# A change to a kernel

A Trainium2 kernel in raw Bass. Each change is traced through the code before it is run; then its result is given, and at the end why.

## The inputs

From the reference program:

~~~python
D_MODEL = 1024
BATCH = 1
SEQ = 256
DEPTH = 1
MEM_LEN = 256
MOBA_HEADS = 8
MOBA_HEAD_DIM = 64
MOBA_BLOCK = 256
MOBA_TOPK = 3
MOBA_Q_CHUNK = 32
RET_HEADS = 4
RET_QK_DIM = 128
RET_V_DIM = 128
RET_CHUNK = 128
ROPE_BASE = 10000.0
MEM_HEADS = 4
MEM_HEAD_DIM = 128
REL_BUCKETS = 32
REL_MAX_DIST = 2048
D_FF = 2816
CONV_WIDTH = 3
EPS = 1e-6
NEG_INF = -1e30
MOBA_W = MOBA_HEADS * MOBA_HEAD_DIM
RET_QK_W = RET_HEADS * RET_QK_DIM
RET_V_W = RET_HEADS * RET_V_DIM
MEM_W = MEM_HEADS * MEM_HEAD_DIM
IN_SIZES = (MOBA_W, MOBA_W, MOBA_W, RET_QK_W, RET_QK_W, RET_V_W, RET_V_W, MEM_W, D_MODEL, D_MODEL, D_MODEL)
IN_SPLIT_AT = tuple(int(s) for s in np.cumsum(IN_SIZES)[:-1])
D_IN = int(sum(IN_SIZES))
DEPTH_2 = 2
CHUNK = 64
RMS_EPS = 1e-6
M_HEADS = 4
M_HEAD_DIM = D_MODEL // 4
M_WIDTH = M_HEADS * M_HEAD_DIM
CONV_K = 4
P_GROUPS = 4
P_WINDOWS = (2, 4, 8, 16)
P_GROUP_DIM = D_MODEL // 4
P_WIDTH = P_GROUPS * P_GROUP_DIM
A_OUT_IN = M_WIDTH + P_WIDTH
C_HEADS = 8
def setup_inputs(seed=0):
    out = dict(first_inputs(seed))
    for name, value in second_inputs(seed + 1).items():
        if name != "x":
            out[name + "_2"] = value
    return out
def setup_inputs(seed=0):
    import zlib
    import numpy as np
    out = dict(_drawn_inputs(seed))
    spreads = {}
    factors = {'g_mix': 2.688,
     'ret_gn_gain': 5.795,
     'g_mem': 8.0,
     'g_ffn': 2.864,
     'conv_b': 2.73,
     'a_conv_b_2': 4.038,
     'a_head_norm_g_2': 7.662,
     'a_skip_2': 8.0,
     'c_norm_g_2': 8.0,
     'c_q_norm_g_2': 8.0,
     'c_kv_norm_g_2': 8.0,
     'c_qn_g_2': 8.0,
     'c_kn_g_2': 8.0}
    for name, (base, spread) in spreads.items():
        noise = np.random.default_rng([zlib.crc32(name.encode()), seed]).standard_normal(out[name].shape)
        drawn = base * np.exp(spread * noise) if base else spread * noise
        out[name] = jnp.asarray(drawn.astype(out[name].dtype))
    for name, factor in factors.items():
        out[name] = (out[name] * factor).astype(out[name].dtype)
    return out
~~~

## The kernel

This version passes the check below. Parts that the changes do not touch are left out, as marked.

~~~python
from contextlib import ExitStack
import numpy as np
import concourse.bass as bass
from concourse import mybir
F32 = mybir.dt.float32
F32R = mybir.dt.float32r
I32 = mybir.dt.int32
ALU = mybir.AluOpType
ACT = mybir.ActivationFunctionType
AX = mybir.AxisListType.X
P = 128
D = 1024
S = 256
T = S // P
# ... lines 15 to 22 left out
MOBA_H, RET_H, MEM_H, ML_H, MLA_H = 8, 4, 4, 4, 8
TRI = 384
# ... lines 25 to 36 left out
    at, first, chunks = 0, {}, []
    count = {"act": 0, "dve": 0, "res": 0}
# ... lines 39 to 79 left out
ML0 = p0("aout")
CQ_STEP = p0("ukv") + 1
SCALED = {"mem": 0, "mix": 1, "ckv": p0("cu") + 3, "cq": p0("ukv")}
RS = {"mem": 1, "mix": 2, "ml": 3, "mla": 4, "ckv": 5, "cq": 6}
HALF = {"mix": 0, "ml": 1, "mla": 2}
KT = {"wout": 0, "down": 1, "aout": 4}
RES = {"wout": 0, "down": 4, "aout": 8}
HS = {"ffn": 0, "final": 1, "ml": 2, "mla": 3}
TURNED_FROM = {"ffn": "wout", "ml": "down", "mla": "aout"}
SUMS = ["mem", "mix", "ffn", "final", "ml", "mla", "ckv", "cq"]
CU = {"ckv": (0, 256), "pe": (256, 320), "cq": (320, 704)}
CUW = (320, 384)
Z0 = p0("cz")
def piece_of(e):
    return Z0 + (e + 2) // 2
def head_at(n):
    for kind, start, count in (("moba", MOBA0, MOBA_H), ("ret", RET0, RET_H), ("mem", MEM0, MEM_H)):
# ... lines 97 to 104 stand in the diff
    return JOBS.index((kind, h))
SMAX = [j for j in range(len(JOBS)) if JOBS[j][0] != "ret"]
TURNED = [j for j in range(len(JOBS)) if JOBS[j][0] != "moba" or JOBS[j][1] % 2 == 0]
def program(nc, ins, out):
    ctx = ExitStack()
    with ctx:
        def sb(name, shape, dt=F32):
            return ctx.enter_context(nc.sbuf_tensor(name, shape, dt))
        def sem(name):
            return ctx.enter_context(nc.semaphore(name))
        def overlay(size, *groups):
            made = []
            for group in groups:
                with ExitStack() as own:
                    made.append([own.enter_context(nc.sbuf_tensor(*g)) for g in group])
            sb(f"overlay_{groups[0][0][0]}", [P, size // 4], F32)
            return made
        raw = sb("raw", [P, RING, PIECE])
        whi = sb("whi", [P, RING, PIECE], F32R)
        wlo = sb("wlo", [P, RING, PIECE], F32R)
# ... lines 125 to 142 left out
             ("xmhi", [P, KB, S], F32R), ("xmlo", [P, KB, S], F32R), ("zm", [P, KB, S], F32),
             ("xc", [P, KB, S], F32)],
            [("f1", [P, PIECE], F32), ("f2", [P, PIECE], F32), ("f3", [P, PIECE], F32),
             ("q_ml", [P, KB, S], F32), ("k_ml", [P, KB, S], F32)],
            [("f4", [P, PIECE], F32), ("f5", [P, PIECE], F32), ("f6", [P, PIECE], F32),
             ("xp", [P, T, D], F32), ("zp", [P, KB, S], F32)],
            [("cz", [P, T, D], F32), ("qn_c", [P, T, MLA_H, P], F32), ("qp_c", [P, T, MLA_H, 64], F32),
             ("kn_c", [P, T, MLA_H, P], F32), ("v_c", [P, T, MLA_H, P], F32), ("kpe", [P, T, MLA_H, 64], F32),
             ("cu", [P, T, 704], F32), ("cqhi", [P, 5, S], F32R), ("cqlo", [P, 5, S], F32R)],
            [("f7", [P, PIECE], F32), ("f8", [P, PIECE], F32), ("f9", [P, PIECE // 2], F32),
             ("f10", [P, PIECE], F32), ("f11", [P, PIECE], F32), ("f12", [P, PIECE // 2], F32),
             ("ohi", [P, MLA_H, S], F32R), ("olo", [P, MLA_H, S], F32R)])
        xres = sb("xres", [P, T, D])
        [[xn], [qk_t, prob]] = overlay(
            8192, [("xn", [P, T, D], F32)],
            [("qk_t", [P, 2, 512], F32), ("prob", [P, 2, 512], F32)])
        prob_t = sb("prob_t", [P, 2, 512])
# ... lines 160 to 166 stand in the diff
             ("csin", [P, T, 32], F32), ("ccos", [P, T, 32], F32), ("ang", [P, 2, T, 32], F32),
             ("kpr", [P, T, 64], F32)])
        ident = sb("ident", [P, P])
# ... lines 170 to 176 stand in the diff
        hs = sb("hs", [P, 4, T, 2])
        rrow = sb("rrow", [P, S])
        rs_a = sb("rs_a", [P, 2, 16])
        junk = sb("junk", [P, S])
        nmax = sb("nmax", [P, 4, T])
        psumr = sb("psumr", [P, 4, T])
        rsum = sb("rsum", [P, T])
        bn = sb("bn", [P, T, 6])
        mv = sb("mv", [P, T, 2])
        wgate = sb("wgate", [P, KB, 8])
        wghi = sb("wghi", [P, KB, 8], F32R)
        wglo = sb("wglo", [P, KB, 8], F32R)
        gcol = sb("gcol", [P, 2, T, 4])
        posi = sb("posi", [P, T], I32)
        posf = sb("posf", [P, T])
        kss = sb("kss", [P, 2, T, MLA_H])
# ... lines 193 to 199 stand in the diff
        A = [ctx.enter_context(nc.psum_tensor(f"head{i}", [P, 512], F32)) for i in range(4)]
        s_piece = [sem(f"piece_loaded{i}") for i in range(RING)]
        s_hi = sem("hi_ready")
        s_lo = sem("lo_ready")
        s_mm = sem("piece_multiplied")
        s_part = sem("chunk_in_piece_multiplied")
        s_emptied = {"act": sem("chunk_emptied_by_act"), "dve": sem("chunk_emptied_by_dve"),
                     "res": sem("residual_added")}
        s_res = s_emptied["res"]
        s_kt, s_hg, s_diag, s_rm, s_rrow, s_tap, s_tapx, s_zd = (sem(n) for n in (
            "first_tokens_multiplied", "final_gain_applied", "diagonal_ready", "row_multiplied", "row_tile_ready",
            "conv_taps_done", "xm_taps_done", "gated_by_tanh"))
        s_act = sem("act_own_order")
        s_dve = sem("dve_own_order")
        s_pool = sem("pool_own_order")
        s_x, s_par, s_mem, s_c1, s_c2, s_gfin, s_pos, s_rel = (sem(n) for n in (
            "x_loaded", "params_loaded", "mem_loaded", "consts1_loaded", "consts2_loaded",
            "gfin_loaded", "positions_loaded", "rel_loaded"))
        s_memt, s_xt, s_inhi, s_inlo, s_hi0, s_lo0 = (sem(n) for n in (
            "mem_columns_loaded", "x_columns_loaded", "inputs_hi", "inputs_lo", "first_half_hi", "first_half_lo"))
# ... lines 220 to 228 stand in the diff
        s_rot, s_ident, s_half = sem("rotated"), sem("ident_loaded"), sem("halves_ready")
        s_tanh, s_cv, s_gelu, s_h, s_hhi, s_hlo = (sem(n) for n in (
            "tanh_ready", "conv_last_tap", "gelu_ready", "ffn_hidden", "ffn_hidden_hi", "ffn_hidden_lo"))
        s_conv, s_fhi = sem("conv_ready"), sem("form_hi_ready")
        s_gh, s_gl, s_gm, s_gg, s_gt, s_gr, s_gx, s_gct, s_gcol = (sem(n) for n in (
            "gate_weights_hi", "gate_weights_lo", "gates_multiplied", "gates_scaled", "gates_shifted",
            "gate_rows", "gate_rows_act", "gate_cols_turned", "gate_cols"))
        s_xmlo, s_silu, s_xclo, s_mixm, s_mixhi, s_mixlo, s_yb, s_ybhi, s_yblo = (sem(n) for n in (
            "xm_lo", "xc_tanh", "xc_lo", "pool_mixed", "mix_hi", "mix_lo", "yb_ready", "yb_hi", "yb_lo"))
        s_mo, s_mw, s_mx, s_mp, s_mden, s_mss, s_mn, s_mt, s_mya, s_myhi, s_mylo = (sem(n) for n in (
            "ml_scored", "ml_w", "ml_exp", "ml_probs", "ml_denominator", "ml_squares", "ml_normed", "ml_turned",
            "ya_ready", "ya_hi", "ya_lo"))
        s_sin, s_ang = sem("sines_ready"), sem("angles_ready")
        s_csq, s_csqr, s_cpe, s_crk, s_ckpe, s_ckn = (sem(n) for n in (
            "mla_squared", "mla_squares_read", "mla_pe_ready", "mla_k_rstd", "mla_k_pe_ready", "mla_k_scaled"))
        s_rs = sem("rstd_ready")
        s_ot, s_ohi, s_olo, s_cz, s_co, s_out = (sem(n) for n in (
            "mla_o_turned", "mla_o_hi", "mla_o_lo", "mla_z_multiplied", "mla_out_multiplied", "out_ready"))
        s_lpt = sem("mla_pe_turned")
        s_lt, s_ltq, s_ltp, s_ls, s_lse, s_lx, s_lp, s_lpe, s_lo_, s_ln = (sem(n) for n in (
            "mla_turned", "mla_qk_copied", "mla_pe_copied", "mla_scored", "mla_biased", "mla_probs",
            "mla_probs_turned", "mla_probs_copied", "mla_weighed", "mla_done"))
        s_gat = sem("gate_weights_loaded")
        s_rc = sem("rotary_loaded")
        s_zero = sem("zeros_ready")
        s_hm = sem("ml_h_gated")
# ... lines 255 to 261 stand in the diff
        hc = lambda i: half[:, i:i + 1]
        def wait_chunk(eng, c):
            _, _, piece, part = CHUNKS[c]
            if part is None:
                eng.wait_ge(s_mm, piece + 1)
            else:
                eng.wait_ge(s_part, part)
        def chunk_free(eng, c):
            if c >= 0:
                eng.wait_ge(s_emptied[CHUNKS[c][0]], CHUNKS[c][1])
        def bank(c, t=0):
            return G[2 * (c % 2) + t]
        def fills(name):
            base, kb = TURN[name]
            return base, (kb + 1) // 2, kb
        DEST = {"ya": (x1hi, x1lo, 0),
                "yr": (x1hi, x1lo, 4), "ym": (x0hi, x0lo, 4), "merged": (x0hi, x0lo, 0),
                "ffn": (x1hi, x1lo, 0), "ml": (x0hi, x0lo, 0), "mla": (x0hi, x0lo, 0),
# ... lines 280 to 320 left out
        def _(sp):
# ... lines 322 to 334 left out
            with sp.Fori(1, rounds) as r:
                for j in range(RING):
                    sp.wait_ge(s_lo, r * RING + (j + 1 - RING))
                    sp.dma_start(raw[:, j, :], ins["weights"][bass.ds(r * RING + j, 1)]
# ... lines 339 to 349 left out
        def _(pe):
            mm = nc.tensor.matmul
            def passes(o, xh, xl, wh, wl, start, stop):
                mm(o, xh, wh, start=start, stop=False)
                mm(o, xh, wl, start=False, stop=False)
                return mm(o, xl, wh, start=False, stop=stop)
            def passes_t(o, xh, xl, wh, wl, start, stop):
                mm(o, wh, xh, start=start, stop=False)
                mm(o, wh, xl, start=False, stop=False)
                return mm(o, wl, xh, start=False, stop=stop)
# ... lines 360 to 379 left out
            def turn(name, which, ts=(0, 1)):
                base, n, kbs = fills(name)
                for i in which:
# ... lines 383 to 387 left out
                    if name == "ya":
                        pe.wait_ge(s_jn, job("moba", MOBA_H - 1) + 1)
# ... lines 390 to 413 left out
            def row_tile(n):
                pe.wait_ge(s_diag, n)
                for t in range(T):
                    i = mm(A[0][:, t * P:t * P + P], ones[:, :], junk[:, t * P:t * P + P], start=True, stop=True)
# ... lines 418 to 488 left out
                ws = slice(b * P + kb * 2 * P, b * P + kb * 2 * P + P)
                return passes_t(bank(c0("up") + n)[:, b * S:b * S + S], x1hi[:, kb, :], x1lo[:, kb, :],
                                whi[:, r, ws], wlo[:, r, ws], kb == 0 and b == 0, kb == KB - 1 and b == 1)
            def head_turn(p):
                if head_at(p) is None:
                    return
                kind, h = head_at(p)
                j = job(kind, h)
                if j not in TURNED:
                    return
                n = TURNED.index(j)
                if kind == "moba" and h == 0:
                    chunk_free(pe, c0("qkv") + 2)
                if kind == "ret" and h == 0:
                    pe.wait_ge(s_rot, 1)
                if kind == "mem" and h == 0:
                    chunk_free(pe, c0("qkv") + 7)
# ... lines 506 to 512 stand in the diff
                for i, s_ in enumerate((qs, ks)):
                    for t in range(T):
                        ins_ = nc.tensor.transpose(A[0][:, i * S + t * P:i * S + t * P + P],
                                                   tok[:, s_, t, c], ident[:, :])
                ins_.then_inc(s_jt, 1)
            def turned_buf(j):
                n = max(i for i, m in enumerate(TURNED) if m <= j)
                return n, qk_t[:, n % 2, :]
            def head_score(p):
                if head_at(p - 1) is None:
                    return
                kind, h = head_at(p - 1)
                j = job(kind, h)
                n, qk = turned_buf(j)
                pe.wait_ge(s_jte, n + 1)
                if j >= 1:
                    pe.wait_ge(s_jse, j)
                if kind == "moba":
                    rows_ = slice((h % 2) * 64, (h % 2) * 64 + 64)
                    mm(A[1][:, 0:P], qk[rows_, 0:P], qk[rows_, S:S + P], start=True, stop=True)
                    i = mm(A[1][:, P:P + S], qk[rows_, P:S], qk[rows_, S:2 * S], start=True, stop=True)
                elif kind == "ret":
                    mm(A[1][:, 0:S], qk[:, S:S + P], qk[:, 0:S], start=True, stop=True)
                    i = mm(A[1][:, S:S + P], qk[:, S + P:2 * S], qk[:, P:S], start=True, stop=True)
                else:
                    for t in range(T):
                        i = mm(A[1][:, t * S:t * S + S], qk[:, t * P:t * P + P], qk[:, S:2 * S],
# ... lines 540 to 557 left out
            def head_weigh(p):
                if head_at(p - 3) is None:
                    return
                kind, h = head_at(p - 3)
                j = job(kind, h)
                if j >= 1:
                    pe.wait_ge(s_jn, j)
                if kind == "ret":
                    pe.wait_ge(s_jse, j + 1)
                    chunk_free(pe, c0("qkv") + 5)
                    src = [(0, 0, 0), (1, 0, P), (1, 1, 2 * P)]
                    buf, vs, w = prob[:, j % 2, :], 5, P
                else:
                    pe.wait_ge(s_jpe, SMAX.index(j) + 1)
                    src = [(t, k, i * P) for i, (t, k, _) in enumerate(prob_blocks(kind))]
                    buf = prob_t[:, SMAX.index(j) % 2, :]
                    vs, w = (2, 64) if kind == "moba" else (9, P)
                for i, (t, k, col) in enumerate(src):
                    last = mm(A[3][:, t * P:t * P + w], buf[:, col:col + P],
# ... lines 577 to 590 stand in the diff
                    i = passes_t(A[1][0:8, 0:S], x0hi[:, kb, :], x0lo[:, kb, :],
                                 wghi[:, kb, :], wglo[:, kb, :], kb == 0, kb == KB - 1)
                i.then_inc(s_gm, 1)
            def gate_shift():
                pe.wait_ge(s_gg, 1)
                mm(A[1][0:4, S:2 * S], ident[0:8, 4:8], rows[0:8, 0, :], start=True, stop=True).then_inc(s_gt, 1)
            def gate_cols():
                pe.wait_ge(s_gx, 3)
                pe.wait_ge(s_gr, 2)
                for g, row in enumerate((1, 3)):
                    for t in range(T):
                        i = nc.tensor.transpose(A[1][:, (g * T + t) * 4:(g * T + t) * 4 + 4],
                                                rows[0:4, row, t * P:t * P + P], ident[0:4, 0:4])
                i.then_inc(s_gct, 1)
            def pool_mix(p):
                b = p - (p0("pool") - 3)
                if not 0 <= b < 4:
# ... lines 608 to 613 left out
                for j in range(2):
                    cb = 2 * b + j
                    for st in range(T):
                        i = mm(A[2 + b % 2][:, j * S:j * S + S], xp[:, st, cb * P:cb * P + P],
                               poolb[:, cb // 2, st, :], start=st == 0, stop=st == T - 1)
                i.then_inc(s_mixm, 1)
            def ml_weigh(h):
                pe.wait_ge(s_mp, h + 1)
                for t in range(T):
                    for i, st in enumerate(range(t + 1)):
                        col = t * P if st == 0 else S
                        mm(A[3][:, t * S:t * S + S], prob[:, h % 2, col:col + P],
                           v_ml[:, st, h * S:h * S + S], start=i == 0, stop=st == t)
                for t in range(T):
                    for i, st in enumerate(range(t + 1)):
                        col = t * P if st == 0 else S
                        last = mm(A[0][:, 400 + t:401 + t], prob[:, h % 2, col:col + P], ones[:, 0:1],
                                  start=i == 0, stop=st == t)
                return last
            def ml_score(h):
                chunk_free(pe, c0("wk") + h)
                for st in range(T):
                    o = A[1][:, 0:S] if st == 0 else A[1][:, S:S + P]
                    qs = slice(0, S) if st == 0 else slice(P, S)
                    for d in range(2):
                        i = mm(o, k_ml[:, 2 * h + d, st * P:st * P + P], q_ml[:, 2 * h + d, qs],
                               start=d == 0, stop=d == 1)
                return mm(A[0][:, 0:S], sel[0:4, h, :], rows[0:4, 2, :], start=True, stop=True)
# ... lines 642 to 695 left out
            def mla_score(h):
# ... lines 697 to 702 left out
                for t, (o, kw) in enumerate((((0), P), ((P), S))):
                    mm(A[1][:, o:o + kw], qk[:, t * P:t * P + P], qk[:, S:S + kw], start=True, stop=False)
                    i = mm(A[1][:, o:o + kw], pt[rows_, t * P:t * P + P], pt[rows_, S:S + kw],
# ... lines 706 to 717 left out
            def mla_weigh(h):
# ... lines 719 to 721 left out
                for i, (t, k) in enumerate(((0, 0), (1, 0), (1, 1))):
                    last = mm(A[3][:, t * P:t * P + P], prob_t[:, h % 2, i * P:i * P + P],
# ... lines 724 to 781 left out
                        mla_turn(e)
                    if e < 2:
                        mla_pe_turn(2 * e)
                        mla_pe_turn(2 * e + 1)
                    if e < 6:
                        z_unit(e)
                    else:
                        out_unit(e)
            def first_piece():
                for half in range(2):
                    pe.wait_ge(*((s_lo0, 1) if half == 0 else (s_lo, 1)))
                    for t in range(T):
                        ts = slice(t * P, t * P + P)
                        for kb in (2 * half, 2 * half + 1):
                            pe.wait_ge(s_inlo, kb // 2 + 1)
                            ws = slice(kb * 512, kb * 512 + 512)
                            i = passes(bank(0, t)[:, :], x1hi[:, kb, ts], x1lo[:, kb, ts], whi[:, 0, ws],
                                       wlo[:, 0, ws], kb == 0, False)
# ... lines 800 to 807 stand in the diff
                head_turn(p)
                ml_step(p)
                for name, which in turn_steps(p):
                    turn(name, which)
                if p == p0("xp") + 3:
                    row_tile(2)
                    gate_logits()
                if p == p0("xp") + 5:
                    gate_shift()
                if p == p0("xp") + 9:
                    gate_cols()
                pool_mix(p)
                for name, of in (("wout", "merged"), ("xp", "ml"), ("cu", "mla")):
                    if p == p0(name):
                        pe.wait_ge(s_tlo, fills(of)[0] + 2)
                    if p == p0(name) + 1:
                        turn(of, (2, 3))
                    if p == p0(name) + 2:
# ... lines 826 to 839 left out
                if name in CROSSED:
                    mid = {p0("wout") + 3: lambda: turn("ffn", (0, 1)),
                           p0("cu") + 3: lambda: turn("ckv", (0,))}.get(p)
# ... lines 843 to 935 left out
        def _(act):
            count = [0]
            def order(i):
                count[0] += 1
                i.then_inc(s_act, 1)
                act.wait_ge(s_act, count[0])
            def split(p):
# ... lines 943 to 947 left out
                nc.scalar.copy(whi[:, p % RING, :], raw[:, p % RING, :]).then_inc(s_hi, 1)
# ... lines 949 to 979 left out
            def row_copy(n):
                act.wait_ge(s_rm, n)
                nc.scalar.copy(rrow[:, :], A[0][:, 0:S]).then_inc(s_rrow, 1)
# ... lines 983 to 1043 left out
            def split_first():
                act.wait_ge(s_piece[0], 16)
                nc.scalar.copy(whi[:, 0, 0:D], raw[:, 0, 0:D]).then_inc(s_hi0, 1)
                nc.scalar.copy(whi[:, 0, D:PIECE], raw[:, 0, D:PIECE]).then_inc(s_hi, 1)
            def turn_hi(name, which):
                base, _, kbs = fills(name)
                hi, _, d0 = DEST[name]
                act.wait_ge(s_mm, FREE[name])
                for i in which:
                    if i == 2 and name in FREE_2:
                        act.wait_ge(s_mm, FREE_2[name])
                    act.wait_ge(s_turn, base + i + 1)
                    b, m = turn_bank(name, i), min(2, kbs - 2 * i)
                    if isinstance(gain(name, 0), float):
                        last = nc.scalar.activation(
                            hi[:, d0 + 2 * i:d0 + 2 * i + 2, :].rearrange("p k s -> p (k s)"), b[:, :],
                            ACT.Copy, scale=gain(name, 0))
                    else:
                        for j in range(m):
# ... lines 1063 to 1073 stand in the diff
                    n = SMAX.index(j)
                    w = len((0, 1, 2, 3) if JOBS[j][0] == "mem" else (0, 1, 2)) * P
                    act.wait_ge(s_jp, n + 1)
                    nc.scalar.copy(prob_t[:, n % 2, 0:w], A[2][:, 0:w]).then_inc(s_jpe, 1)
                if head_at(p - 1) and head_at(p - 1)[0] != "ret":
                    kind, h = head_at(p - 1)
                    j = job(kind, h)
                    n = SMAX.index(j)
                    act.wait_ge(s_jse, j + 1)
                    spans = ((0, S), (S, 2 * S)) if kind == "mem" else ((0, P), (P, TRI))
                    for t, (a, b) in enumerate(spans):
                        i = nc.scalar.activation(prob[:, j % 2, a:b], prob[:, j % 2, a:b], ACT.Exp,
                                                 bias=nmax[:, n % 4, t:t + 1], scale=1.0,
                                                 accum_out=psumr[:, n % 4, t:t + 1])
                    i.then_inc(s_jx, 1)
            def ml_act(p):
                e = p - ML0
                if 0 <= e < ML_H:
                    act.wait_ge(s_mw, e + 1)
                    w = prob_t[:, e % 2, :]
                    nc.scalar.activation(w[:, 0:S], w[:, 0:S], ACT.Exp, bias=gcol[:, 0, 0, e:e + 1], scale=1.0)
                    nc.scalar.activation(w[:, S:TRI], w[:, S:TRI], ACT.Exp,
                                         bias=gcol[:, 0, 1, e:e + 1], scale=1.0).then_inc(s_mx, 1)
# ... lines 1097 to 1106 left out
                for h in {3: (0,), 4: (1,), 5: (2, 3)}.get(e, ()):
# ... lines 1108 to 1127 left out
            def gates_act(p):
                q = p - p0("xp")
                if q == 6:
# ... lines 1131 to 1133 left out
                    nc.scalar.activation(rows[0:4, 0, :], rows[0:4, 0, :], ACT.Ln, bias=1.0).then_inc(s_gx, 1)
# ... lines 1135 to 1137 left out
                if q == 9:
                    act.wait_ge(s_gct, 1)
                    nc.scalar.copy(gcol[:, :, :, :].rearrange("p a t h -> p (a t h)"),
# ... lines 1141 to 1179 left out
            def mla_tail():
# ... lines 1181 to 1184 left out
                for e in range(14):
# ... lines 1186 to 1189 left out
                    if 2 <= e < MLA_H + 2:
                        act.wait_ge(s_lp, e - 1)
                        nc.scalar.copy(prob_t[:, e % 2, 0:TRI], A[2][:, 0:TRI]).then_inc(s_lpe, 1)
                    if e in (2, 6):
                        z_tanh((e - 2) // 4)
                    if 1 <= e < MLA_H + 1:
                        h = e - 1
                        act.wait_ge(s_lse, h + 1)
                        for t, (a, b) in enumerate(((0, P), (P, TRI))):
                            i = nc.scalar.activation(prob[:, h % 2, a:b], prob[:, h % 2, a:b], ACT.Exp,
                                                     bias=nmax[:, h % 4, t:t + 1], scale=1.0,
                                                     accum_out=psumr[:, h % 4, t:t + 1])
                        i.then_inc(s_lx, 1)
                    if e < 2:
                        for k in (2 * e, 2 * e + 1):
                            act.wait_ge(s_lpt, k + 1)
                            nc.scalar.copy(pe_q[:, k, :], A[3 - k % 2][:, :]).then_inc(s_ltp, 1)
                    k_scale(e + 2)
            def empty(p, late):
                for c, (owner, number, end, part) in enumerate(CHUNKS):
# ... lines 1210 to 1221 left out
                    if name in ("memkv", "qkv", "z"):
# ... lines 1223 to 1235 left out
                        if name == "z" and n == 4:
                            act.wait_ge(s_jo, MOBA_H)
# ... lines 1238 to 1244 left out
                    elif name == "up":
# ... lines 1246 to 1249 left out
                        for b in range(2):
                            blk = kind * FB + 2 * i + b
                            o = nc.scalar.activation(buf[:, b, :], u_up[:, n % 2, b, :], ACT.Identity,
                                                     bias=pcol("conv_b", blk), scale=pcol("conv_w", 88 + blk))
                        o.then_inc(s_cv, 1)
                    elif name == "xm":
                        for b in range(2):
                            blk = 2 * n + b
                            nc.scalar.activation(xc[:, blk, :], prob[:, n % 2, b * S:b * S + S], ACT.Identity,
                                                 bias=pcol("a_conv_b", blk), scale=pcol("a_conv_w", 24 + blk))
                        nc.scalar.copy(xmhi[:, 2 * n:2 * n + 2, :].rearrange("p k s -> p (k s)"),
# ... lines 1261 to 1280 left out
                    elif name == "wv":
                        for t in range(T):
                            done = nc.scalar.copy(v_ml[:, t, n * 512:n * 512 + 512], bank(c, t)[:, :])
# ... lines 1284 to 1309 left out
                                                        ACT.Copy, scale=rs_col("ckv", t))
                    if owner == "act":
                        done.then_inc(s_emptied["act"], 1)
            act.wait_ge(s_par, 16)
            input_hi("mem", (0, 1))
            act.dma_start(relb[0:32, :], ins["rel_bias"]).then_inc(s_rel, 16)
            act.dma_start(onehot[:, :], ins["onehot"]).then_inc(s_c1, 16)
            split_first()
            act.dma_start(xres[:, :, :].rearrange("p t d -> p (t d)"), ins["x"]).then_inc(s_x, 16)
            act.dma_start(decay[:, :, :].rearrange("p h n -> p (h n)"), ins["decay"]).then_inc(s_c1, 16)
            act.dma_start(rcos[:, :, :].rearrange("p t n -> p (t n)"), ins["rcos"]).then_inc(s_rc, 16)
            act.dma_start(rsin[:, :, :].rearrange("p t n -> p (t n)"), ins["rsin"]).then_inc(s_rc, 16)
            act.dma_start(wgate[:, :, :].rearrange("p k g -> p (k g)"), ins["wgate"]).then_inc(s_gat, 16)
            act.dma_start(posi[:, :], ins["positions"]).then_inc(s_pos, 16)
            input_hi("mem", (2, 3))
            split(1)
            for p in range(Z0):
# ... lines 1327 to 1334 stand in the diff
                if p == 2:
                    input_hi("mix", range(4))
                if p == 20:
                    act.wait_ge(s_gat, 16)
                    nc.scalar.copy(wghi[:, :, :], wgate[:, :, :]).then_inc(s_gh, 1)
                if p == p0("aout") + 4:
                    mla_angles()
                boundary(p)
                for name, step in SCALED.items():
                    if step == p:
                        squares(name)
                for name, which in turn_steps(p):
                    turn_hi(name, which)
                if p == p0("up"):
                    act.dma_start(gfin[:, :], ins["gfin"]).then_inc(s_gfin, 16)
                    for dst, src in ((poolb[:, :, :, :].rearrange("p g t s -> p (g t s)"), "poolb"),
                                     (mtri[:, :], "mtri"), (mmla[:, :], "mmla"), (invf[:, :], "invf"),
# ... lines 1352 to 1355 left out
                if 3 < i < 25 and i % 2 == 0:
                    act.wait_ge(s_h, (i - 2) // 2)
                    k = i - 4
                    nc.scalar.copy(hthi[:, k:k + 2, :], ubuf[:, (k // 2) % 2, :, :]).then_inc(s_hhi, 1)
# ... lines 1360 to 1363 left out
                if p0("pool") - 3 <= p <= p0("pool"):
                    b = p - (p0("pool") - 3)
                    act.wait_ge(s_mixm, b + 1)
                    nc.scalar.copy(x1hi[:, 2 * b:2 * b + 2, :].rearrange("p k s -> p (k s)"),
                                   A[2 + b % 2][:, :]).then_inc(s_mixhi, 1)
                if p == p0("pool") + 1:
                    for g in range(4):
                        chunk_free(act, c0("pool") + g)
                        nc.scalar.copy(ybhi[:, 2 * g:2 * g + 2, :].rearrange("p k s -> p (k s)"),
# ... lines 1373 to 1380 left out
        def _(dve):
            V = nc.vector
            count = [0]
            def order(i):
                count[0] += 1
                i.then_inc(s_dve, 1)
                dve.wait_ge(s_dve, count[0])
# ... lines 1388 to 1575 left out
            def head_dve(p):
# ... lines 1577 to 1596 left out
                                        ALU.mult).then_inc(s_jn, 1)
                    else:
                        n = SMAX.index(j)
                        order(V.reciprocal(rsum[:, :], psumr[:, n % 4, :]))
                        s_, w = (0, 64) if kind == "moba" else (7, P)
                        for t in range(T):
                            i = V.tensor_scalar(tok[:, s_, t, h * w:h * w + w], A[3][:, t * P:t * P + w],
                                                rsum[:, t:t + 1], None, ALU.mult)
                        i.then_inc(s_jn, 1)
                if head_at(p - 1):
                    kind, h = head_at(p - 1)
                    j = job(kind, h)
                    pr = prob[:, j % 2, :]
                    dve.wait_ge(s_js, j + 1)
                    if kind == "ret":
                        V.tensor_tensor(pr[:, 0:TRI], A[1][:, 0:TRI], decay[:, h, :], ALU.mult).then_inc(s_jse, 1)
                    else:
# ... lines 1614 to 1620 stand in the diff
                                                         ALU.mult, ALU.add))
                            spans = ((0, P), (P, TRI))
                        else:
                            order(V.tensor_scalar(pr, A[1][:, :], P ** -0.5, None, ALU.mult))
                            spans = ((0, S), (S, 2 * S))
                        for t, (a, b) in enumerate(spans):
                            i = V.tensor_reduce(nmax[:, n % 4, t:t + 1], pr[:, a:b], AX, ALU.max, negate=True)
                        i.then_inc(s_jse, 1)
                if head_at(p) and job(*head_at(p)) in TURNED:
                    n = TURNED.index(job(*head_at(p)))
                    dve.wait_ge(s_jt, n + 1)
                    V.tensor_copy(qk_t[:, n % 2, :], A[0][:, :]).then_inc(s_jte, 1)
            def gates_dve(p):
                q = p - p0("xp")
                if q == 4:
                    dve.wait_ge(s_gm, 1)
                    dve.wait_ge(s_rrow, 2)
# ... lines 1638 to 1656 left out
            def ml_dve(p):
# ... lines 1658 to 1662 left out
                if 0 <= e < ML_H:
                    w = prob_t[:, e % 2, :]
                    V.tensor_tensor(w[:, 0:S], A[0][:, 0:S], mtri[:, :], ALU.add)
                    V.tensor_tensor(w[:, S:TRI], A[0][:, P:S], mtri[:, 0:P], ALU.add).then_inc(s_mw, 1)
# ... lines 1667 to 1671 left out
                if 0 <= e < ML_H:
                    dve.wait_ge(s_mx, e + 1)
                    V.tensor_tensor(prob[:, e % 2, 0:TRI], A[1][:, 0:TRI], prob_t[:, e % 2, 0:TRI],
# ... lines 1675 to 1739 left out
            def mla_pe_k():
# ... lines 1741 to 1747 left out
                order(V.tensor_tensor(kpr[:, :, :], cu[:, :, a_:b_],
                                      par[:, kp:kp + 64].unsqueeze(1).broadcast_to([P, T, 64]), ALU.mult))
# ... lines 1750 to 1757 left out
            def mla_k():
# ... lines 1759 to 1768 left out
                for t in range(T):
                    r = rqk[:, 1, t, :].unsqueeze(2)
                    i = V.tensor_tensor(kpe[:, t, :, :], kpr[:, t, :].unsqueeze(1).broadcast_to([P, MLA_H, 64]),
                                        r.broadcast_to([P, MLA_H, 64]), ALU.mult)
# ... lines 1773 to 1795 left out
            def mla_bias(h):
                pr = prob[:, h % 2, :]
                dve.wait_ge(s_ls, h + 1)
                for t, (a, b) in enumerate(((0, P), (P, TRI))):
# ... lines 1800 to 1802 left out
                for t, (a, b) in enumerate(((0, P), (P, TRI))):
# ... lines 1804 to 1852 left out
            def empty(p):
                for c, (owner, number, end, part) in enumerate(CHUNKS):
# ... lines 1855 to 1875 left out
                    elif name in ("up", "xm", "zp", "zm"):
# ... lines 1877 to 1884 left out
                        i = V.tensor_tensor(dst, bank(c)[:, :].rearrange("p (b s) -> p b s", b=2),
                                            rrow[:, :].unsqueeze(1).broadcast_to([P, 2, S]), ALU.mult)
# ... lines 1887 to 1930 left out
                    b = p - (p0("pool") - 3)
                    dve.wait_ge(s_mixhi, b + 1)
                    V.tensor_tensor(x1lo[:, 2 * b:2 * b + 2, :].rearrange("p k s -> p (k s)"),
                                    A[2 + b % 2][:, :],
                                    x1hi[:, 2 * b:2 * b + 2, :].rearrange("p k s -> p (k s)").bitcast(F32),
                                    ALU.subtract).then_inc(s_mixlo, 1)
                if p == p0("ukv"):
                    mla_pe_k()
                if p == p0("uq") + 2:
                    mla_q_pe()
                empty(p)
            mla_tail()
        @block.gpsimd
        def _(pool):
            Q = nc.gpsimd
            count = [0]
            def order(i):
# ... lines 1948 to 1973 stand in the diff
                for t in range(T):
                    v = tok[:, s_, t, :].rearrange("p (h d) -> p h d", h=RET_H)
                    a, b = v[:, :, 0:64], v[:, :, 64:128]
                    cos = rcos[:, t, :].unsqueeze(1).broadcast_to([P, RET_H, 64])
                    sin = rsin[:, t, :].unsqueeze(1).broadcast_to([P, RET_H, 64])
                    tmp = tok[:, 12, :, :].rearrange("p t (n h d) -> p (t n) h d", n=2, h=RET_H)
                    Q.tensor_tensor(tmp[:, 0], a, cos, ALU.mult)
                    Q.tensor_tensor(tmp[:, 1], b, sin, ALU.mult)
                    Q.tensor_tensor(tmp[:, 2], a, sin, ALU.mult)
                    order(Q.tensor_tensor(tmp[:, 3], b, cos, ALU.mult))
                    Q.tensor_tensor(a, tmp[:, 0], tmp[:, 1], ALU.subtract)
                    order(Q.tensor_tensor(b, tmp[:, 2], tmp[:, 3], ALU.add))
            Q.memset(junk[:, :], 0.0).then_inc(s_rot, 1)
            for i in range(11):
                u = ubuf[:, i % 2, :, :]
                pool.wait_ge(s_gelu, i + 1)
                pool.wait_ge(s_tap, 2 * i + 2)
                Q.tensor_tensor(u, gbuf[:, i % 2, :, :], u, ALU.mult).then_inc(s_h, 1)
                pool.wait_ge(s_hhi, i + 1)
                Q.tensor_tensor(htlo[:, 2 * i:2 * i + 2, :], u, hthi[:, 2 * i:2 * i + 2, :].bitcast(F32),
                                ALU.subtract).then_inc(s_hlo, 1)
            Q.memset(rows[0:4, 4, :], 0.0).then_inc(s_zero, 1)
            for g in range(4):
                pool.wait_ge(s_ybhi, g + 1)
                k = slice(2 * g, 2 * g + 2)
                Q.tensor_tensor(yblo[:, k, :].rearrange("p k s -> p (k s)"), ybt[:, g, :],
# ... lines 2000 to 2002 left out
            for blk in range(KB):
                i = Q.tensor_scalar(xc[:, blk, :], xc[:, blk, :], hc(12 + blk), None, ALU.mult)
# ... lines 2005 to 2008 left out
            for t in range(T):
                v = qpe[:, t, :, :]
                order(Q.tensor_tensor(v, qp_c[:, t, :, :],
                                      par[:, qp:qp + 64].unsqueeze(1).broadcast_to([P, MLA_H, 64]), ALU.mult))
                a, b = v[:, :, 0:32], v[:, :, 32:64]
                cos = ccos[:, t, :].unsqueeze(1).broadcast_to([P, MLA_H, 32])
                sin = csin[:, t, :].unsqueeze(1).broadcast_to([P, MLA_H, 32])
                tmp = pe_t[:, :, :].rearrange("p a (n h d) -> p (a n) h d", n=2, h=MLA_H)
                Q.tensor_tensor(tmp[:, 0], a, cos, ALU.mult)
                Q.tensor_tensor(tmp[:, 1], b, sin, ALU.mult)
                Q.tensor_tensor(tmp[:, 2], a, sin, ALU.mult)
                order(Q.tensor_tensor(tmp[:, 3], b, cos, ALU.mult))
                Q.tensor_tensor(a, tmp[:, 0], tmp[:, 1], ALU.subtract)
                i = Q.tensor_tensor(b, tmp[:, 2], tmp[:, 3], ALU.add)
# ... lines 2023 to 2028 left out
def constants():
    f = lambda a: np.ascontiguousarray(a, dtype=np.float32)
    i = np.arange(P)
    onehot = np.zeros((P, TRI), np.float32)
    d = 255 - np.arange(TRI)
    for j in range(TRI):
        if d[j] >= 0:
            onehot[rel_buckets(d[j:j + 1])[0], j] = 1.0
        else:
            onehot[32, j] = NEG
# ... lines 2039 to 2059 left out
    return {"ident": f(np.eye(P)), "onehot": onehot, "decay": f(dec.reshape(P, -1)),
            "rcos": f(to_tiles(np.cos(ang))), "rsin": f(to_tiles(np.sin(ang))),
# ... lines 2062 to 2140 left out
def kernel(**inputs):
# ... lines 2142 to 2147 left out
    ins = {n: nc.dram_tensor(f"in_{n}", v.shape, mybir.dt.from_np(v.dtype), kind="ExternalInput").ap()
           for n, v in arrays.items()}
    out = nc.dram_tensor("out_x", (S, D), F32, kind="ExternalOutput").ap()
# ... lines 2151 to 2153 left out
~~~

## The check

Each version is built for the chip and then run in the instruction-level simulator with its race detector on. The run must end, and the outputs must be finite and agree with the reference within bounds. A version can fail by a data race, a semaphore race, a deadlock, NaN or inf, wrong values, a read of memory that it has not written, or a refusal by the build. The simulator fills memory that was never written with NaN and refuses most reads of bytes that still belong to an earlier tile.

## Change 1, to the kernel above

~~~diff
--- before.py
+++ after.py
@@ -97,8 +97,7 @@
         if start <= n < start + count:
             return kind, n - start
     return None
-def rel_heads(n):
-    return {9: (6, 7)}.get(n, (n - 3,) if 3 <= n < 9 else ())
+REL_STEP = 3
 LATE_SPLIT = (p0("up"), p0("xp") - 1, p0("xp"), p0("xp") + 1, p0("cu") - 1, p0("cu"), p0("cu") + 1)
 JOBS = [head_at(n) for n in range(MOBA0, MEM0 + MEM_H)]
 def job(kind, h):
@@ -160,7 +159,7 @@
         [[bias, decay, rcos, rsin, onehot, brows], [poolb, mtri, mmla, invf, sel, rows, csin, ccos, ang, kpr]] = overlay(
             8192 + RET_H * TRI * 4 + 1024 + 3 * TRI * 4,
             [("bias", [P, MOBA_H, S], F32), ("decay", [P, RET_H, TRI], F32), ("rcos", [P, T, 64], F32),
-             ("rsin", [P, T, 64], F32), ("onehot", [P, TRI], F32), ("brows", [P, 2, TRI], F32)],
+             ("rsin", [P, T, 64], F32), ("onehot", [P, TRI], F32), ("brows", [P, TRI], F32)],
             [("poolb", [P, 4, T, S], F32), ("mtri", [P, S], F32), ("mmla", [P, TRI], F32),
              ("invf", [P, 32], F32), ("sel", [P, ML_H, P], F32),
              ("rows", [8, 5, S], F32),
@@ -170,7 +169,7 @@
         par = sb("par", [P, NPAR])
         half = sb("half", [P, 20])
         relb = sb("relb", [P, MOBA_H])
-        relw = sb("relw", [P, 2, P])
+        ones = sb("ones", [P, P])
         stats = sb("stats", [P, 32])
         rstd = sb("rstd", [P, 32])
         hrstd = sb("hrstd", [P, 3, T])
@@ -193,7 +192,6 @@
         qss = sb("qss", [P, T, MLA_H])
         kpss = sb("kpss", [P, T])
         rqk = sb("rqk", [P, 2, T, MLA_H])
-        ones = relw[:, 0, :]
         hm = [qk_t[:, i, :].rearrange("p (t d) -> p t d", t=T) for i in range(2)]
         ybt = om[:, :, :].rearrange("p t (n s) -> p (t n) s", s=512)
         G = [ctx.enter_context(nc.psum_tensor(f"gemm{i}", [P, 512], F32)) for i in range(4)]
@@ -220,9 +218,8 @@
         s_memt = [s_memt, sem("mem_columns_loaded_2")]
         s_ss, s_turn, s_thi, s_tlo = (sem(n) for n in (
             "squares_summed", "turned", "turned_hi", "turned_lo"))
-        s_rb, s_rbw, s_rbs, s_bias = (sem(n) for n in (
-            "rel_rows", "rel_lhs", "rel_rows_copied", "bias_loaded"))
-        s_rbd = [sem(f"rel_rows_stored{i}") for i in range(2)]
+        s_rb, s_rbs, s_rbd, s_bias = (sem(n) for n in (
+            "rel_rows", "rel_rows_copied", "rel_rows_stored", "bias_loaded"))
         s_jt, s_jte, s_js, s_jse, s_jx, s_jp, s_jpe, s_jo, s_jn = (sem(n) for n in (
             "head_turned", "head_turned_copied", "head_scored", "scores_biased", "probs_ready",
             "probs_turned", "probs_turned_copied", "head_weighed", "head_done"))
@@ -255,7 +252,8 @@
         s_mskip = sem("ml_skip_scaled")
         s_memset = sem("memset")
         s_store = sem("out_stored")
-        scratch = nc.dram_tensor("bias_rows", (MOBA_H, P * TRI), F32, kind="Internal").ap()
+        rows_out = nc.dram_tensor("bias_rows", (MOBA_H, TRI), F32, kind="Internal").ap()
+        skewed = bass.AP(tensor=rows_out.tensor, offset=P - 1, ap=[[-1, P], [TRI, MOBA_H], [1, S]])
         def pcol(name, i=0):
             a = PCOL[name][0] + i
             return par[:, a:a + 1]
@@ -506,7 +504,7 @@
                 if n >= 1:
                     pe.wait_ge(s_jte, n)
                 else:
-                    pe.wait_ge(s_rbs, MOBA_H)
+                    pe.wait_ge(s_rbs, 1)
                     pe.wait_ge(s_ident, 16)
                 qs, ks = {"moba": (0, 1), "ret": (3, 4), "mem": (7, 8)}[kind]
                 c = slice((h // 2 if kind == "moba" else h) * P, (h // 2 if kind == "moba" else h) * P + P)
@@ -577,14 +575,11 @@
                               tok[:, vs, k, h * w:h * w + w],
                               start=k == 0, stop=i + 1 == len(src) or src[i + 1][0] != t)
                 last.then_inc(s_jo, 1)
-            def rel_rows(h):
-                pe.wait_ge(s_rbw, h + 1)
-                if h >= 1:
-                    pe.wait_ge(s_rbs, h)
-                else:
-                    pe.wait_ge(s_c1, 32)
-                mm(A[3][:, 0:TRI], relw[0:33, h % 2, :], onehot[0:33, :],
-                   start=True, stop=True).then_inc(s_rb, 1)
+            def rel_rows():
+                pe.wait_ge(s_memset, 1)
+                pe.wait_ge(s_rel, 16)
+                pe.wait_ge(s_c1, 32)
+                mm(A[3][0:MOBA_H, 0:TRI], relb[0:33, :], onehot[0:33, :], start=True, stop=True).then_inc(s_rb, 1)
             def gate_logits():
                 pe.wait_ge(s_gl, 1)
                 for kb in range(KB):
@@ -800,8 +795,8 @@
                 i.then_inc(s_mm, 1)
             first_piece()
             for p in range(1, Z0):
-                for h in rel_heads(p):
-                    rel_rows(h)
+                if p == REL_STEP:
+                    rel_rows()
                 head_weigh(p)
                 head_prob_turn(p)
                 head_score(p)
@@ -1063,11 +1058,9 @@
                             last = nc.scalar.activation(hi[:, d0 + 2 * i + j, :], b[:, j * S:j * S + S],
                                                         ACT.Copy, scale=gain(name, 2 * i + j))
                     last.then_inc(s_thi, 1)
-            def rel_copy(h):
-                act.wait_ge(s_rb, h + 1)
-                if h >= 2:
-                    act.wait_ge(s_rbd[h % 2], 16 * (h // 2))
-                nc.scalar.copy(brows[:, h % 2, :], A[3][:, 0:TRI]).then_inc(s_rbs, 1)
+            def rel_copy():
+                act.wait_ge(s_rb, 1)
+                nc.scalar.copy(brows[0:MOBA_H, :], A[3][0:MOBA_H, 0:TRI]).then_inc(s_rbs, 1)
             def head_act(p):
                 if head_at(p - 2) and head_at(p - 2)[0] != "ret":
                     j = job(*head_at(p - 2))
@@ -1327,8 +1320,8 @@
                 if p not in LATE_SPLIT:
                     split(p + 2)
                 empty(p - 1, True)
-                for h in rel_heads(p):
-                    rel_copy(h)
+                if p == REL_STEP:
+                    rel_copy()
                 head_act(p)
                 ml_act(p)
                 xc_act(p)
@@ -1614,7 +1607,7 @@
                         n = SMAX.index(j)
                         if kind == "moba":
                             if h == 0:
-                                dve.wait_ge(s_bias, 16 * MOBA_H)
+                                dve.wait_ge(s_bias, 16)
                             V.scalar_tensor_tensor(pr[:, 0:P], A[1][:, 0:P], 0.125, bias[:, h, P:S],
                                                    ALU.mult, ALU.add)
                             order(V.scalar_tensor_tensor(pr[:, P:TRI], A[1][:, P:TRI], 0.125, bias[:, h, :],
@@ -1948,26 +1941,12 @@
                 count[0] += 1
                 i.then_inc(s_pool, 1)
                 pool.wait_ge(s_pool, count[0])
-            Q.memset(relw[32:33, :, :], 1.0).then_inc(s_memset, 1)
-            pool.wait_ge(s_memset, 1)
-            pool.wait_ge(s_rel, 16)
-            for h in range(MOBA_H):
-                if h >= 2:
-                    pool.wait_ge(s_rb, h - 1)
-                Q.tensor_copy(relw[0:32, h % 2, :], relb[0:32, h:h + 1].broadcast_to([32, P])).then_inc(s_rbw, 1)
-                if h >= 1:
-                    pool.wait_ge(s_rbs, h)
-                    pool.dma_start(scratch[h - 1].rearrange("(p n) -> p n", p=P), brows[:, (h - 1) % 2, :])\
-                        .then_inc(s_rbd[(h - 1) % 2], 16)
-            pool.wait_ge(s_rbs, MOBA_H)
-            Q.memset(ones, 1.0).then_inc(s_memset, 1)
-            pool.dma_start(scratch[MOBA_H - 1].rearrange("(p n) -> p n", p=P), brows[:, (MOBA_H - 1) % 2, :])\
-                .then_inc(s_rbd[(MOBA_H - 1) % 2], 16)
-            for i in range(2):
-                pool.wait_ge(s_rbd[i], 16 * MOBA_H // 2)
-            for h in range(MOBA_H):
-                pool.dma_start(bias[:, h, :], scratch[h, P - 1:P - 1 + P * (TRI - 1)]
-                               .rearrange("(p n) -> p n", p=P)[:, 0:S]).then_inc(s_bias, 16)
+            Q.memset(ones[:, :], 1.0)
+            Q.memset(relb[32:33, :], 1.0).then_inc(s_memset, 1)
+            pool.wait_ge(s_rbs, 1)
+            pool.dma_start(rows_out, brows[0:MOBA_H, :]).then_inc(s_rbd, 16)
+            pool.wait_ge(s_rbd, 16)
+            pool.dma_start(bias[:, :, :], skewed).then_inc(s_bias, 16)
             pool.wait_ge(s_rc, 32)
             for s_, c in ((3, 3), (4, 4)):
                 chunk_free(pool, c0("qkv") + c)
~~~

### Trace

1. The diff, hunk by hunk.
- `rel_heads` becomes `REL_STEP = 3`.
- `brows` shrinks from [P,2,TRI] to [P,TRI] inside its overlay.
- `relw` [P,2,P] becomes a separate `ones` [P,P], and the alias `ones = relw[:, 0, :]` goes.
- `s_rbw` goes, and `s_rbd` becomes one semaphore.
- `scratch` (8, P*TRI) becomes `rows_out` (8, TRI) plus a hand-built read pattern `skewed`.
- `head_turn` waits `s_rbs` >= 1, where it was 8.
- `rel_rows` is one matmul into `A[3][0:8, 0:384]`, and `rel_copy` is one copy of 8 partitions.
- PE and ACT call them once, at p = 3.
- DVE waits `s_bias` >= 16, where it was 128.
- Pool does two memsets, one store and one load.

2. Matmul shapes. `relb[0:33, :]` is the stationary operand: K = 33, M = 8. `onehot[0:33, :]` is the moving operand: K = 33, N = 384. The output is [8, 384], 1536 bytes, inside one 2 KiB bank. Both inputs start at partition 0 and both are F32. The result at (h, n) is the sum over b of relb[b,h]·onehot[b,n]. The old product had relw[b,m] = relb[b,h] for every m, so all 128 rows equalled this one row. Row 32 carries 1.0 against NEG, as before. `start=True, stop=True` makes a single complete group. The values agree.

3. Who writes `relb[0:33]`? ACT's `act.dma_start(relb[0:32, :], ...)` increments `s_rel` by 16. Pool's `Q.memset(relb[32:33, :], 1.0)` increments `s_memset` to 1. These ranges are disjoint, so their lack of mutual order is harmless. PE waits on both. `onehot` and `decay` each add 16 to `s_c1`, and the wait is for 32, the full sum of both, so no partial count of either can satisfy it. Rows 33 to 127 of `relb` are never written and never read. The memset starts at partition 32 with one partition, as the old memset of `relw[32:33]` did.

4. Could PE and ACT block each other at p = 3? The relb, onehot and decay DMAs are all issued by ACT before its loop. `split_first` needs piece 0 only. PE then issues the matmul and increments `s_rb` to 1. ACT at p = 3 runs `split(5)` and `empty(2, True)`, then `rel_copy` waits `s_rb` >= 1. The matmul precedes PE's own step-3 piece work, so PE does not need `split(5)` to reach it. The old h = 0 pair sat at the same two places. Pool's memsets have no waits before them. No cycle is found here.

5. `A[3]` hazards. The first write to it stands where the old `rel_rows(0)` stood, at p = 3. Its reader is the ACT copy, which increments `s_rbs` to 1. The next visible writer is `head_weigh`, first active three steps after the first head. PE has by then passed `pe.wait_ge(s_rbs, 1)` in `head_turn` with n = 0. Only one increment of `s_rbs` exists now, so that wait covers the copy completely. Any use of `A[3]` by `turn_bank` is left out; the old code kept this bank busy from step 3 to step 9, a superset of the new use.

6. Bias rows to DRAM. ACT writes `brows[0:8, :]`; Pool waits `s_rbs` >= 1, then stores [8, 384] into `rows_out` (8, 384). The shapes match. Pool waits `s_rbd` >= 16 before loading. The Trainium skill's page on DMA requires exactly this semaphore wait for a DMA that reads what an earlier one wrote, since queue order is not enough. `s_rbd` has one producer, so a mixed count is impossible.

7. Does `skewed` name the right elements? Element (p, h, s) is 127 − p + 384h + s. The old source was flat index 127 + 383p + s within head h, which equals 384p + (127 − p + s): column 127 − p + s of row p. All rows were the same, so the values match.
- p = 0, h = 0, s = 0: 127.
- p = 64, h = 3, s = 100: 63 + 1152 + 100 = 1315, column 163 of head 3.
- p = 127, h = 7, s = 255: 0 + 2688 + 255 = 2943.
- Minimum: 127 − 127 = 0. Maximum: 127 + 2688 + 255 = 3070, below 3072.

Each column is at most 382, so no head spills into the next.

8. Is the pattern a legal operand? It is in DRAM, so the partition rule for dim 0 does not bind it. Shape [128, 8, 256] matches `bias[:, :, :]`, whose partitions are in dim 0. The last dim is contiguous: 1024 descriptors of 1 KiB, 64 per engine. Overlapping source rows are allowed because a source may repeat. The destination names each element once. The step of −1 in dim 0 is new. The Trainium skill does not say whether a DMA accepts a negative DRAM step; dim 0 is only a start address per run here. This remains a small builder risk.

9. DVE's wait. One load increments `s_bias` by 16, and `dve.wait_ge(s_bias, 16)` needs all of it. A leftover 128 elsewhere would hang, but every printed wait was changed.

10. `ones` now has its own bytes, and its memset carries no increment. Who orders its readers? Readers are `row_tile` and `ml_weigh`, long after the ret heads, where PE waits `s_rot` >= 1. That increment belongs to a later Pool instruction, `Q.memset(junk...)`. Each Q7 is strict FIFO, and an instruction completes only when all eight cores finish, so completion of the junk memset implies completion of the ones memset. The cross-core warning concerns a Pool reader starting early; no Pool instruction reads `ones` or `relb`. The index forms `ones[:, :]` and `ones[:, 0:1]` work on the new tensor.

11. `s_memset` formerly reached 2 and now stops at 1. Its only printed waits are the removed Pool wait and PE's new one for 1. A left-out wait for 2 cannot be seen. The old `ones` readers were likewise covered by `s_rot`, so nothing printed requires one.

12. Overlay space. The first group is 8192 + 6144 + 512 + 512 + 1536 + 1536 = 18432 bytes. The second is 8192 + 1024 + 1536 + 128 + 2048 + 5120 + 256 + 256 + 512 + 512 = 19584. The reserved size is 19968. `relw` to `ones` saves 512 bytes. `bias`, `decay`, `rcos`, `rsin` and `onehot` keep their offsets, and `brows` only loses its tail, so the later overlay writers meet no new live bytes. The `brows` store is finished before `s_bias` can rise, and the DVE head work depends on that.

13. Removed blocks. `s_rbw` incremented and was waited only in the removed code. The double-buffer waits on `s_rbs` and `s_rbd` go along with the second slot. In the printed lines, `relw` and `scratch` have no surviving use.

14. Weighing. No ordering or value fault follows from the printed lines. The riskiest new access is the negative-step read of `rows_out`, closed for order by `pool.wait_ge(s_rbd, 16)` and for bounds by the range 0 to 3070. The expectation is a pass, with a builder objection to that pattern or an unseen wait on an old count as the remaining doubt.

Verdict before the run: it passes the check (chance of passing: 86 in 100).

### Result

The version was refused by the build.

~~~text
ValueError: I-7942: neuron-cc cannot compile the DMA traced at kernel.py:1949. Its source access pattern on bias_rows is [[-1, 128], [384, 8], [1, 256]] ([step, count] in elements, after Bass reshaped it to match the other side), starting at element 127. Dim 0 has a step of -1, and only a later dim may step backwards through DRAM. Issue one DMA for each step of dim 0, or copy in forward order and reorder afterwards (a matmul with a flipped identity reverses the partitions of finite values).
  line 2131, in kernel: r = _run(nc, [{f"in_{n}": v for n, v in arrays.items()}], core_ids=[0])
~~~

## Trying a fix

The build refuses the source of the load into `bias`. The change's `skewed` has offset `P - 1` = 127 and `ap=[[-1, P], [TRI, MOBA_H], [1, S]]`, which is the message's [[-1, 128], [384, 8], [1, 256]] on `bias_rows`. Dim 0 steps by -1 because partition p starts at column 127 - p. Step 8 noticed this step but rated it a small risk; its bounds do not matter to the refusal. The removed read stepped by 383 through 128 copies of each row, turning the shift forward. A repair must supply a positive dim 0 with the same values. Replicating the eight rows during the one store does that, keeping one matmul, one copy, one store and one load.

~~~diff
--- before.py
+++ after.py
@@ -253,6 +253,6 @@
         s_memset = sem("memset")
         s_store = sem("out_stored")
-        rows_out = nc.dram_tensor("bias_rows", (MOBA_H, TRI), F32, kind="Internal").ap()
-        skewed = bass.AP(tensor=rows_out.tensor, offset=P - 1, ap=[[-1, P], [TRI, MOBA_H], [1, S]])
+        rows_out = nc.dram_tensor("bias_rows", (MOBA_H, P, TRI), F32, kind="Internal").ap()
+        skewed = bass.AP(tensor=rows_out.tensor, offset=P - 1, ap=[[TRI - 1, P], [P * TRI, MOBA_H], [1, S]])
         def pcol(name, i=0):
             a = PCOL[name][0] + i
@@ -1945,5 +1945,5 @@
             Q.memset(relb[32:33, :], 1.0).then_inc(s_memset, 1)
             pool.wait_ge(s_rbs, 1)
-            pool.dma_start(rows_out, brows[0:MOBA_H, :]).then_inc(s_rbd, 16)
+            pool.dma_start(rows_out, brows[0:MOBA_H, :].unsqueeze(1).broadcast_to([MOBA_H, P, TRI])).then_inc(s_rbd, 16)
             pool.wait_ge(s_rbd, 16)
             pool.dma_start(bias[:, :, :], skewed).then_inc(s_bias, 16)
~~~

Dim 0 now steps by +383. Element (p, h, s) is 127 + 383p + 49152h + s, column 127 - p + s of copy p; the maximum is 393087, below 393216. The store still adds 16 to `s_rbd`, and the load still waits for it. The new risk is the zero-step source in the store, a broadcast that a DMA may read; its destination names each element once. A fault hidden by the refusal remains possible, but a pass is likely. Chance of passing: 85 in 100.

The patched version failed with a data race.

~~~text
RaceCondition: Serialization hazard (Pool instruction with Q7 core 2 writing SBUF partitions 32-47 then Pool instruction with Q7 core 0 writing SBUF partitions 32-47): the earlier instruction is Pool instruction #5 and engine Pool is only synchronized with Pool instructions through #4 when the current instruction issues; two Q7 cores both reading, or both writing, the same 16 SBUF partitions at the same time can corrupt data and hang the Pool engine (seen on trn2 hardware). Make the Pool engine wait for the earlier instruction's completion before it issues the current one.
Earlier instruction:
I-7937 :  PL Memset out=[dt.float32@ones_set:[[128, 128], [1, 128]]] mode=Const constant=1065353216 
Current instruction:
I-7938 :  PL Memset out=[dt.float32@relb_set+256:[[8, 1], [1, 8]]] mode=Const constant=1065353216  update:S[memset]++1
~~~

### A second try, on top of the first

The first fault is gone: the message no longer names `bias_rows`, and another fault that the refusal hid now shows. Change 1 set `Q.memset(ones[:, :], 1.0)` directly before `Q.memset(relb[32:33, :], 1.0)`. The Q7 cores are counted from the operand's start partition. In the earlier instruction, I-7937, core 2 writes partitions 32-47 of `ones`; in the current one, I-7938, core 0 writes partitions 32-47 of SBUF for `relb`. Pool is synchronized only through #4, and the `ones` memset is #5. Strict order per core does not order core 2 before core 0, although the bytes differ. A repair can supply a completion wait between the two. Counting both on `s_memset` does that, and PE's wait must then become 2.

~~~diff
--- before.py
+++ after.py
@@ -577,5 +577,5 @@
                 last.then_inc(s_jo, 1)
             def rel_rows():
-                pe.wait_ge(s_memset, 1)
+                pe.wait_ge(s_memset, 2)
                 pe.wait_ge(s_rel, 16)
                 pe.wait_ge(s_c1, 32)
@@ -1942,5 +1942,6 @@
                 i.then_inc(s_pool, 1)
                 pool.wait_ge(s_pool, count[0])
-            Q.memset(ones[:, :], 1.0)
+            Q.memset(ones[:, :], 1.0).then_inc(s_memset, 1)
+            pool.wait_ge(s_memset, 1)
             Q.memset(relb[32:33, :], 1.0).then_inc(s_memset, 1)
             pool.wait_ge(s_rbs, 1)
~~~

Pool issues the `relb` memset only after all cores have finished `ones`, so cores 2 and 0 no longer meet on partitions 32-47. PE's wait for 2 covers both memsets. The later Pool arithmetic stands behind `s_rbs`, which rises only after PE has seen that count, so the reverse hazard is closed too. No cycle is added, since `ones` waits for nothing. The broadcast store's values remain untested by the run, leaving some doubt. Chance of passing: 87 in 100.

The patched version passed the check.

The run confirms that the forward read builds, that the broadcast store delivers right values, and that the wait between the two memsets removes the race; the patched version was not run on a chip. For the check the patch cures both faults, and its added wait or an explicit drain is needed while both memsets stand next to each other on Pool at these partitions. The first try's "A repair must supply a positive dim 0" was too strict, since the message also offers one DMA for each step of dim 0. It gives up the small DRAM tensor: `rows_out` holds 128 copies of each row again. The printed lines show no other place to mend.

## Why change 1 failed

The rule that decides the refusal comes from the message: only a later dim may step backwards through DRAM. Before the change, a row step of `TRI - 1` kept the read forward. The second rule comes from the race message: two Q7 cores must not both read, or both write, the same 16 SBUF partitions at once. Before the change, `pool.wait_ge(s_memset, 1)` followed the memset at partition 32, ahead of the next Pool compute instruction.

On a chip. The build refuses this version, so no program exists and nothing reaches a chip.

The trace in hindsight. Step 8 found the right place and let it go. It noted "The step of −1 in dim 0 is new", then assumed that "dim 0 is only a start address per run here", and step 14 still expected a pass. The elements had been proved right in step 7, but that says nothing of which patterns the compiler accepts. The replaced load was the warning: it paid for a forward step with 128 copies of every row.

Step 10 missed the second fault. It looked for a Pool reader of `ones` or `relb` and found none, but the hazard lies between two writers. Step 3 compared the memset at partition 32 with the old one and overlooked the wait that had followed the old one. Step 14's "No ordering or value fault follows from the printed lines" is therefore false: the two memsets stand in the diff with no wait between them. Whether the `junk` memset covers the readers of `ones` no longer matters: in the patched version the `ones` memset itself raises `s_memset`, and PE waits for 2. The sums in steps 7 and 12 recount correctly.

To carry over. When a change gives a DMA a new access pattern on DRAM, check the sign of the dim 0 step as well as bounds and values: neuron-cc refuses a negative step there and allows one only in a later dim. When two Pool compute instructions start at different partitions, so that two Q7 cores both read, or both write, within the same 16 partitions, look for a completion wait between them, even where their bytes are disjoint.
